# A change to a kernel

A Trainium2 kernel in raw Bass. Each change is traced through the code before it is run; then its result is given, and at the end why.

## The inputs

From the reference program:

~~~python
D_MODEL = 1024
BATCH = 1
SEQ = 1024
DEPTH = 1
HEAD_DIM = 64
NSA_HEADS = 4
NSA_KV_HEADS = 1
NSA_GROUP = NSA_HEADS // NSA_KV_HEADS
CMP_BLOCK = 32
CMP_STRIDE = 16
SEL_BLOCK = 32
SEL_TOPK = 4
WINDOW = 512
FORCE_SCORE = 1.0e4
S5_WIDTH = 256
S5_GROUP = 16
S5_GROUPS = S5_WIDTH // S5_GROUP
S5_STATE = 64
SB_HEADS = 4
D_FF = 2048
CONV_WIDTH = 3
Q_BLOCK = 128
NORM_EPS = 1e-6
NEG_INF = -1e30
N_BRANCHES = 3
NSA_Q = NSA_HEADS * HEAD_DIM
NSA_KV = NSA_KV_HEADS * HEAD_DIM
SB_WIDTH = SB_HEADS * HEAD_DIM
OFF_NSA_Q = 0
OFF_CMP = OFF_NSA_Q + NSA_Q
OFF_SEL = OFF_CMP + 2 * NSA_KV
OFF_WIN = OFF_SEL + 2 * NSA_KV
OFF_NSA_G = OFF_WIN + 2 * NSA_KV
OFF_S5 = OFF_NSA_G + NSA_HEADS * 3
OFF_SB = OFF_S5 + S5_WIDTH
OFF_MG = OFF_SB + 3 * SB_WIDTH
IN_COLS = OFF_MG + N_BRANCHES * D_MODEL
kernel_name = 'hybrid_nsa_s5_stickbreak_convffn'
~~~

The reference program's inputs, by name, type and shape:

~~~text
x: float32 [1, 1024, 1024]
norm_mix: float32 [1, 1024]
w_in: float32 [1, 1024, 4748]
nsa_q_gain: float32 [1, 64]
nsa_k_gain: float32 [1, 3, 64]
cmp_pe: float32 [1, 32, 64]
cmp_wk: float32 [1, 1, 32, 64, 64]
cmp_wv: float32 [1, 1, 32, 64, 64]
s5_a_re: float32 [1, 16, 64]
s5_a_im: float32 [1, 16, 64]
s5_log_dt: float32 [1, 16]
s5_b_re: float32 [1, 16, 64, 16]
s5_b_im: float32 [1, 16, 64, 16]
s5_c_re: float32 [1, 16, 16, 64]
s5_c_im: float32 [1, 16, 16, 64]
s5_d: float32 [1, 16, 16]
s5_w_glu: float32 [1, 256, 256]
w_br_nsa: float32 [1, 256, 1024]
w_br_s5: float32 [1, 256, 1024]
w_br_sb: float32 [1, 256, 1024]
w_out: float32 [1, 1024, 1024]
norm_ffn: float32 [1, 1024]
w_up: float32 [1, 1024, 4096]
conv_w: float32 [1, 3, 4096]
conv_b: float32 [1, 4096]
w_down: float32 [1, 2048, 1024]
~~~

## The kernel

This version passes the check below. Parts that the changes do not touch are left out, as marked.

~~~python
from contextlib import ExitStack
import concourse.bass as bass
from concourse import mybir
F32 = mybir.dt.float32
F32R = mybir.dt.float32r
BF16 = mybir.dt.bfloat16
I32 = mybir.dt.int32
ALU = mybir.AluOpType
ACT = mybir.ActivationFunctionType
AX = mybir.AxisListType
P = 128
D = 1024
L = 1024
KC = D // P
TB = L // P
HALF = 512
HD = 64
NH = 4
# ... lines 19 to 36 left out
PANELS = [("col", OFF_S5), ("col", OFF_S5 + P)]
# ... lines 38 to 41 left out
P_NSAPROJ = len(PANELS)
# ... lines 43 to 49 left out
P_OUT = len(PANELS)
PANELS += [("out", (g, i)) for g in range(2) for i in range(4)]
NP = len(PANELS)
SLOT = 1280
def merge_panel(q):
    if q < 8:
        return P_S5MERGE + q if q < 2 else P_NSAPROJ + 6 + q - 2
    return (P_SBMERGE if q < 16 else P_NSAMERGE) + q % 8
def program(nc, x, norm_mix, w_in, nsa_q_gain, nsa_k_gain, cmp_pe, cmp_wk, cmp_wv,
# ... lines 59 to 61 left out
    with ctx:
        def sb(name, shape, dt=F32, at=ctx):
            return at.enter_context(nc.sbuf_tensor(name, shape, dt))
        def sem(name):
            return ctx.enter_context(nc.semaphore(name))
        ps = ctx.enter_context(nc.psum_tensor("ps", [P, 8, HALF], F32))
# ... lines 68 to 70 left out
        wh = sb("wh", [P, 2, SLOT], F32R)
        wl = sb("wl", [P, 2, SLOT], F32R)
# ... lines 73 to 86 left out
        gain1 = sb("gain1", [P, KC])
# ... lines 88 to 97 left out
        merged = sb("merged", [P, 8, L], at=mix)
# ... lines 99 to 103 left out
        br_h = sb("br_h", [P, 2, L], F32R, at=branch)
        br_l = sb("br_l", [P, 2, L], F32R, at=branch)
# ... lines 106 to 117 left out
        s5w = merged[:, :, :].rearrange("p a n -> p (a n)")
# ... lines 119 to 179 left out
        stat = [a3(3784 + 128 * i, 128).rearrange("p (h c) -> p h c", h=NH) for i in range(2)]
# ... lines 181 to 184 left out
        gateT = merged[0:12, 6, :]
        kcn, kcsq = a3(3656, HD)[0:N_CMP], a3(3720, HD)[0:N_CMP]
        oacc = mixT[:, :, :].rearrange("p c l -> p (c l)").rearrange("p (n x) -> p n x", n=TB)
        th_s5, th_nsa = merged[:, 7, :], kvcT
        sems = {}
        def S(name):
            if name not in sems:
                sems[name] = sem(name)
            return sems[name]
# ... lines 194 to 208 left out
            prod_after.append(n)
        def prod_before(p):
            return prod_after[p - 1] if p else 0
        landed, per_slot = [], [0, 0]
        for p, (kind, arg) in enumerate(PANELS):
            per_slot[p % 2] += 32 if kind == "merge" else 16
            landed.append(per_slot[p % 2])
        block = ctx.enter_context(nc.Block())
        def blocks(br, n):
            return list(range(max(0, n - 4), n + 1)) if br == "win" else list(range(n + 1))
        BLOCKS = [(n, br, kb) for n in range(TB) for br in ("win", "sel") for kb in blocks(br, n)]
        NBL = len(BLOCKS)
        last_of = {(n, br): c for c, (n, br, kb) in enumerate(BLOCKS)}
        def max_units(n):
            return [("max", n, br, h, gr) for br in ("win", "sel") for h in range(NH)
                    for gr in range((len(blocks(br, n)) + 3) // 4)]
        FILLS = 120
# ... lines 226 to 235 stand in the diff
            for i in range(nb):
                PLAN.append(("st", c))
                now = mx[len(mx) * i // (nb - 1):len(mx) * (i + 1) // (nb - 1)] if i < nb - 1 else []
                if i == nb - 1 and n + 1 < TB:
                    now = [("stat", n + 1)]
                PLAN += now[:1]
                if c >= 2:
                    PLAN.append(("pv", c - 2))
                PLAN += now[1:2]
                PLAN += [("o", m) for m in range(TB) if last_of[(m, "sel")] + 4 == c]
                PLAN += rest[len(rest) * c // NBL:len(rest) * (c + 1) // NBL]
                PLAN += now[2:]
                c += 1
        PLAN += [("pv", NBL - 2), ("pv", NBL - 1)]
        PLAN += [("o", m) for m in range(TB) if last_of[(m, "sel")] + 4 >= NBL]
        t6, t6_dve, t6_act = {}, {}, {}
        for op in PLAN:
            if op[0] in ("max", "stat", "o"):
                t6[op] = len(t6)
                t6_act[op] = op[1] if op[0] == "stat" else sum(o[0] == "stat" for o in t6_act)
# ... lines 256 to 264 left out
        def _(eng):
            for t in range(TB):
                eng.dma_start(merged[:, t, :], x[0, t * P:(t + 1) * P, :]).then_inc(S(f"x_in{t}"), 16)
# ... lines 268 to 293 left out
            load(gain1[:, :], norm_mix[0].rearrange("(c p) -> p c", p=P), "gain_in")
            for p, (kind, arg) in enumerate(PANELS):
                if p >= 2:
                    eng.wait_ge(S("w_split"), p - 1)
# ... lines 298 to 327 left out
                if p == P_NSAPROJ:
# ... lines 329 to 331 left out
                if p == P_OUT + 1:
                    eng.wait_ge(S("mT_lo"), KC)
                    for hf in range(2):
                        eng.dma_start(merged[:, 4 * hf:4 * hf + 4, :],
# ... lines 336 to 341 left out
            for k in range(2):
                eng.wait_ge(S("w_split"), NP - 1 + k)
                load_up(0, k)
            eng.wait_ge(S("x2_part"), 16)
            for hf in range(2):
                eng.dma_start(x2_dram[hf * HALF:(hf + 1) * HALF, :].rearrange("(t p) d -> p t d", p=P),
                              merged[:, 4 * hf:4 * hf + 4, :]).then_inc(S("x2_saved"), 16)
# ... lines 349 to 375 left out
        def _(eng):
# ... lines 377 to 392 left out
            def split(p, n, s_in, v_in, s_hi, s_lo):
                eng.wait_ge(s_in, v_in)
                eng.tensor_tensor(wh[:, p, 0:n], raw[:, p, 0:n], zero1[:, 0:1].broadcast_to((P, n)),
                                  ALU.add).then_inc(s_hi[0], 1)
                eng.wait_ge(*s_hi)
                eng.tensor_tensor(wl[:, p, 0:n], raw[:, p, 0:n], wh[:, p, 0:n].bitcast(F32),
                                  ALU.subtract).then_inc(s_lo, 1)
            def split_panel(p):
                if p >= 2:
                    eng.wait_ge(S("prod"), prod_after[p - 2] + (p == 2))
                split(p % 2, n_elem(PANELS[p][0]), S(f"w_in{p % 2}"), landed[p], (S("w_hi"), p + 1), S("w_split"))
# ... lines 404 to 429 left out
            for p in range(2, P_NSAPROJ):
                split_panel(p)
            def s5_part(part, e):
                if part == "in":
                    eng.wait_ge(S("bu_read"), e + 1)
                    eng.tensor_tensor(zin[0], tm[0], tm[1], ALU.add)
                    eng.tensor_tensor(zin[1], tm[2], tm[3], ALU.subtract).then_inc(S("zin_ready"), 1)
                elif part == "out":
                    eng.wait_ge(S("rotated"), e + 1 - S5_ALONE)
                    eng.wait_ge(S("s5_out"), e - 1)
                    eng.tensor_tensor(sst[e % 2][0], tm[0], tm[1], ALU.subtract)
                    eng.tensor_tensor(sst[e % 2][1], tm[2], tm[3], ALU.add).then_inc(S("state_ready"), 1)
# ... lines 442 to 450 left out
                nxt = lacc[c >= C_LAST][(u + 1) % 2]
                if c0:
                    eng.memset(nxt[:, 0:c0], 0.0)
                if u == 0:
                    ins = eng.tensor_copy(nxt[:, c0:HALF], a[:, c0:HALF])
                else:
                    ins = eng.tensor_tensor(nxt[:, c0:HALF], lacc[c >= C_LAST][u % 2][:, c0:HALF], a[:, c0:HALF], ALU.add)
                ins.then_inc(S("lacc_ready"), 1)
                eng.wait_ge(S("lacc_ready"), c + 1 - g)
            for c in range(0, C_LAST, 2):
                s5_part(*PARTS[c])
                sb_sum(c)
                sb_sum(c + 1)
                s5_part(*PARTS[c + 1])
            for c in range(C_LAST, NS):
                if c == C_LAST + 1:
                    eng.wait_ge(S("glu_ps"), 4)
# ... lines 468 to 477 stand in the diff
            select(kwinT[64:96, :], [[0, L]], ALU.not_equal, 1.0, -1, 1)
            then(eng.iota(kselT[64:65, :], pattern=[[1, L]], base=0, channel_multiplier=0,
                          allow_small_or_imprecise_dtypes=True))
            then(eng.iota(kwinT[64:65, :], pattern=[[1, L]], base=0, channel_multiplier=0,
                          allow_small_or_imprecise_dtypes=True))
            then(eng.memset(kselT[96:P, :], 1.0))
            select(kselT[96:P, :], [[1, L]], ALU.is_ge, 0.0, 0, -32)
            select(kselT[96:P, :], [[-1, L]], ALU.is_ge, 0.0, 31, 32)
            then(eng.memset(php, 0.0))
            for i in range(4):
                then(eng.memset(score[:, :, 32 + i:33 + i], -2.0 - i))
                then(eng.memset(tomark[:, :, 4 + i:5 + i], -2.0 - i))
            for i in range(2):
                then(eng.memset(stat[i], 0.0))
                for h in range(NH):
                    then(eng.memset(stat[i][:, h, 0:1], SLOPES[h]))
            eng.wait_ge(S("kT_ps"), 4)
            then(eng.memset(kv_tok[:, :, 128:129], 1.0))
            then(eng.memset(kv_tok[:, :, 191:192], 1.0))
            then(eng.iota(kcmpT[64:65, 0:N_CMP], pattern=[[16, N_CMP]], base=31, channel_multiplier=0,
                          allow_small_or_imprecise_dtypes=True))
            eng.wait_ge(S("cmp_done"), 2)
            then(eng.memset(qT[64:P, :, :, :], 0.0))
            for h in range(NH):
# ... lines 502 to 508 stand in the diff
                split(k, 1024, S(f"up_in{k}"), 16, (S("up_hi"), k + 1), S("up_split"))
            with eng.Fori(1, 16) as j:
                for k in range(2):
                    eng.wait_ge(S("up_done"), 2 * j + (k - 1))
                    split(k, 1024, S(f"up_in{k}"), 16 * j + 16, (S("up_hi"), 2 * j + (k + 1)), S("up_split"))
            for d in range(16):
                if d < 2:
                    eng.wait_ge(S("up_done"), 31 + d)
                else:
                    dn_consumed(eng, d - 2)
                split(d % 2, 1024, S(f"dn_in{d % 2}"), 16 * (d // 2 + 1), (S("dn_hi"), d + 1), S("dn_split"))
        @block.tensor
        def _(eng):
            mm = eng.matmul
            def mm3(out_, ah, al, bh, bl, first, last):
                mm(out_, ah, bh, start=first, stop=False, skip_group_check=True)
                mm(out_, ah, bl, start=False, stop=False, skip_group_check=True)
                return mm(out_, al, bh, start=False, stop=last, skip_group_check=True)
            def norm_transposes(tag, hf):
                eng.wait_ge(S("ident_ready"), 1)
                for c in range(KC):
# ... lines 530 to 535 stand in the diff
                        ins = eng.transpose(ps[:, n_bank(g), k * P:(k + 1) * P],
                                            xn[t % 6][:, c * P:(c + 1) * P], ident[:, :])
                    ins.then_inc(S(tag + "ps"), 1)
            def panel_ready(p):
                eng.wait_ge(S("w_split"), p + 1)
            def col_half(p, hf, bank, part=None):
                s = p % 2
                for kc in range(KC) if part is None else (2 * part, 2 * part + 1):
                    w = slice(kc * P, (kc + 1) * P)
                    t = slice(hf * HALF, (hf + 1) * HALF)
                    ins = mm3(ps[:, bank, :], wh[:, s, w], wl[:, s, w], hTh[:, kc, t], hTl[:, kc, t],
                              kc == 0, kc == KC - 1)
                if part in (None, 3):
                    ins.then_inc(S("prod"), 1)
            def row_panels(p, bank_free):
                for i in range(2):
                    panel_ready(p + i)
                    s = (p + i) % 2
                    for b in range(4):
                        if i == 0:
                            bank_free(b)
                        for r in range(2):
                            tb = 2 * b + r
                            for k in range(4):
# ... lines 560 to 562 left out
                                ins = mm3(ps[:, b, r * 256:(r + 1) * 256], hTh[:, kc, t], hTl[:, kc, t],
                                          wh[:, s, w], wl[:, s, w], kc == 0 and r == 0, kc == KC - 1)
                        if i == 1:
                            ins.then_inc(S("prod"), 1)
                    if i == 0:
                        ins.then_inc(S("prod"), 1)
            def merge_piece(q, piece):
# ... lines 570 to 582 left out
                for hf in range(2):
                    if q == 0:
                        eng.wait_ge(S("glu_sig"), 4)
                    elif q == 16:
                        eng.wait_ge(S("br_read"), 32)
                        eng.wait_ge(S("on_read"), 2 * TB)
                    else:
                        eng.wait_ge(S("br_read"), 2 * (q - 1) + hf + 1)
                    for k in range(2):
                        w = slice(1024 + k * P, 1024 + (k + 1) * P)
                        t = slice(hf * HALF, (hf + 1) * HALF)
                        ins = mm3(ps[:, b0 + 2 + hf, :], wh[:, s, w], wl[:, s, w], br_h[:, k, t], br_l[:, k, t],
                                  k == 0, k == 1)
                    ins.then_inc(S("prod"), 1)
            for hf in range(2):
                norm_transposes("n1", hf)
# ... lines 599 to 612 left out
            def s5_in(e):
# ... lines 614 to 618 left out
                if j == 0:
                    eng.wait_ge(S("main_free"), m + 2 * hf + 1)
# ... lines 621 to 637 left out
            for e in range(S5_ALONE + 1):
                s5_in(e)
                if e in (1, 2, 3, 4):
                    p = 1 + e
                    panel_ready(p)
                    for hf in range(2):
                        m = 2 * p + hf
                        eng.wait_ge(S("main_free"), max(4, m - 3))
                        col_half(p, hf, m % 4)
                if e == 5:
                    row_panels(6, lambda b: eng.wait_ge(S("main_free"), 9 + b))
                if e:
                    s5_out(e - 1)
            def sb_z(c):
                g, h, q, kb, c0, first, last = STEPS[c]
                r = slice(64 * (h % 2), 64 * (h % 2) + 64)
                if c == 0:
                    eng.wait_ge(S("main_free"), 16)
# ... lines 656 to 663 left out
                         start=False, stop=True, skip_group_check=True)
                if not first:
                    eng.wait_ge(S("lacc_ready"), c - g)
                    k = (4 * q + 3 - kb) % 2
                    ins = mm(ps[:, c % 3, c0:HALF], minus1[:, :], lacc[c >= C_LAST][k][:, c0:HALF],
                             start=False, stop=True, skip_group_check=True)
                ins.then_inc(S("r_ready"), 1)
            def sb_pv(c):
                g, h, q, kb, c0, first, last = STEPS[c]
                eng.wait_ge(S("w_ready"), c + 1)
                if first and g >= 2:
                    eng.wait_ge(S("o_read"), g - 1)
                mm(ps[64 * (h % 2):64 * (h % 2) + 64, 3, c0:HALF], vS[:, kb, h * HD:(h + 1) * HD],
                   wt[c >= C_LAST][c % 2][:, c0:HALF], start=first, stop=last, skip_group_check=True).then_inc(S("pv_done"), 1)
            eng.wait_ge(S("consts"), 1)
            def s5_part(part, e):
                if part == "in" and e > S5_ALONE:
                    s5_out(e - 1)
# ... lines 682 to 693 stand in the diff
                s5_part(*parts[1])
                if c < NS:
                    sb_r(c)
                for q, piece in pieces:
                    merge_piece(q, piece)
            for c in range(0, C_LAST, 2):
                sb_pair(c, PARTS[c:c + 2])
            s5_out(15)
            sb_pair(C_LAST)
            eng.wait_ge(S("wglu_in"), 16)
            for k in range(4):
                oc, hf = k // 2, k % 2
                eng.wait_ge(S("yg_ready"), 4)
                for kc in range(2):
                    ins = mm(ps[:, 4 + k, :], wglu[:, kc * 256 + oc * P:kc * 256 + (oc + 1) * P],
                             mixT[:, kc, hf * HALF:(hf + 1) * HALF], start=kc == 0, stop=kc == 1)
                ins.then_inc(S("glu_ps"), 1)
            for c in range(C_LAST + 2, NS + 4, 2):
                sb_pair(c, pieces=MERGE_AT(c) + MERGE_AT(c + 1))
            p = P_NSAPROJ
# ... lines 714 to 717 left out
            def q_bank(b):
                if b < 2:
                    eng.wait_ge(S("main_free"), 17 + b)
# ... lines 721 to 723 left out
            row_panels(p + 3, lambda b: eng.wait_ge(S("main_free"), 19 + b))
            panel_ready(p + 5)
            for hf in range(2):
                eng.wait_ge(S("main_free"), 23 + hf)
                for kc in range(KC):
                    w = slice(kc * 12, kc * 12 + 12)
                    t = slice(hf * HALF, (hf + 1) * HALF)
                    ins = mm3(ps[0:12, hf, :], wh[:, (p + 5) % 2, w], wl[:, (p + 5) % 2, w],
                              hTh[:, kc, t], hTl[:, kc, t], kc == 0, kc == KC - 1)
                ins.then_inc(S("prod"), 1)
# ... lines 734 to 741 left out
            eng.wait_ge(S("br_read"), 8)
# ... lines 743 to 749 left out
            for b in range(2):
# ... lines 751 to 753 left out
                else:
                    eng.wait_ge(S("main_free"), 24)
# ... lines 756 to 759 left out
            eng.wait_ge(S("main_free"), 25)
            eng.transpose(ps[0:HD, 2, 0:N_CMP], kcn, ident[0:N_CMP, 0:N_CMP]
                          ).then_inc(S("kcmpT_ps"), 1)
            def fill(k):
                q, r = 4 + k // 10, k % 10
                p = merge_panel(q)
                if r < 8:
                    hf = r // 4
                    if r == 0:
                        panel_ready(p)
                    if r % 4 == 0:
                        if q == 4:
                            eng.wait_ge(S("cmp_read"), 1 + hf)
                        else:
                            eng.wait_ge(S("th_done"), 2 * (q - 1) + hf + 1)
                    col_half(p, hf, hf, r % 4)
                    return
                hf = r - 8
                if q == 8 and hf == 0:
                    eng.wait_ge(S("br_ready"), 4)
# ... lines 780 to 790 stand in the diff
                if t6_dve[op]:
                    eng.wait_ge(S("t6_read"), t6_dve[op])
                if t6_act[op]:
                    eng.wait_ge(S("stat_read"), t6_act[op])
            def x_free(i):
                if i < 2:
                    eng.wait_ge(S("cs_read"), 2)
                elif i - 2 in (4, 9):
                    eng.wait_ge(S("mk_read"), 1 + (i - 2) // 9)
                else:
                    eng.wait_ge(S("pcT_read"), i - 1 - (i > 6))
            eng.wait_ge(S("q_normed"), 1)
            eng.wait_ge(S("kT_read"), 4)
            for op in PLAN:
                kind, n = op[0], op[1]
                if kind == "fill":
                    fill(n)
                elif kind == "q":
# ... lines 809 to 818 left out
                        eng.wait_ge(S("q_even"), 4)
                        eng.wait_ge(S("q_odd"), 4)
                    for m in range(4 * n, 4 * n + 4):
                        for h in range(NH):
                            c0 = (m % 2) * NB + h * N_CMP
                            ins = mm(ps[:, 4 + m // 2, c0:c0 + N_CMP], qT[0:HD + 1, m, h, :],
                                     kcmpT[0:HD + 1, 0:N_CMP], start=True, stop=True, skip_group_check=True)
                    ins.then_inc(S("cs_fill"), 1)
                elif kind == "pc":
                    i = n + n // 4
                    eng.wait_ge(S("pc_ready"), n // 4 + 1)
                    x_free(i)
                    for h in range(NH):
                        ins = eng.transpose(ps[0:N_CMP, 4 + i % 2, h * P:(h + 1) * P], pcmp[:, n % 4, h, :],
                                            ident[:, :])
                    ins.then_inc(S("pc_fill"), 1)
                elif kind == "pvc":
                    eng.wait_ge(S("pcT_read"), n + 1)
# ... lines 837 to 843 stand in the diff
                                 vcmp[0:N_CMP, 0:HD], start=True, stop=True, skip_group_check=True)
                    ins.then_inc(S("pvc_done"), 1)
                elif kind == "mk":
                    i = 4 + 5 * n
                    eng.wait_ge(S("mask_ready"), n + 1)
                    x_free(i)
                    for m in range(4):
                        ins = mm(ps[96:P, 4 + i % 2, m * P:(m + 1) * P], mbias[:, m, :], ident[:, :],
                                 start=True, stop=True, skip_group_check=True)
                    ins.then_inc(S("mk_fill"), 1)
                elif kind == "max":
                    br, h, gr = op[2:]
                    kb = blocks(br, n)
                    part = kb[4 * gr:4 * gr + 4]
                    kT, rows = (kselT, P) if br == "sel" else (kwinT, HD + 1)
                    if t6[op] == 0:
                        eng.wait_ge(S("cs_read"), 4)
                    else:
# ... lines 862 to 874 left out
                elif kind == "stat":
# ... lines 876 to 878 left out
                    for h in range(NH):
                        ins = mm(ps[64:96, 6, h * P:(h + 1) * P], stat[n % 2][:, h, :], ident[:, :],
# ... lines 881 to 927 left out
            for g in range(2):
                for i in range(4):
                    p = P_OUT + 4 * g + i
                    s = p % 2
                    panel_ready(p)
                    for tb in range(TB):
                        if i == 0:
                            if g:
                                eng.wait_ge(S("x2_part"), tb + 1)
                            elif tb < 2:
                                eng.wait_ge(S("th_done"), 47 + tb)
                            elif tb < 4:
                                eng.wait_ge(S("br_read"), 45 + tb)
                            else:
                                eng.wait_ge(S("t6_read"), len(t6) - TB)
                                eng.wait_ge(S("on_read"), 2 * TB)
                                eng.wait_ge(S("st_exp"), NBL)
                        for k in range(2):
                            kc = 2 * i + k
                            eng.wait_ge(S("mT_lo"), kc + 1)
                            t = slice(tb * P, (tb + 1) * P)
                            w = slice(k * HALF, (k + 1) * HALF)
                            ins = mm3(ps[:, tb, :], hTh[:, kc, t], hTl[:, kc, t], wh[:, s, w], wl[:, s, w],
                                      kc == 0, kc == KC - 1)
                        if i == 3:
# ... lines 953 to 959 stand in the diff
                for k in range(2):
                    eng.wait_ge(S("up_split"), 4 * jj + (2 * u + k + 1))
                    if not peeled:
                        eng.wait_ge(S("up_read"), 4 * jj + (2 * u + k - 3))
                    for hf in range(2):
                        if peeled:
                            eng.wait_ge(S("n2lo"), 16 if u or hf or k else 12)
                        for kc in range(KC):
                            w = slice(kc * P, (kc + 1) * P)
                            t = slice(hf * HALF, (hf + 1) * HALF)
                            ins = mm3(ps[:, 4 * u + 2 * k + hf, :], wh[:, k, w], wl[:, k, w],
                                      hTh[:, kc, t], hTl[:, kc, t], kc == 0, kc == KC - 1)
                    ins.then_inc(S("up_done"), 1)
            for u in range(2):
                up_pair(0, u, True)
            with eng.Fori(1, 8) as jj:
                for u in range(2):
                    up_pair(jj, u, False)
            for d in range(16):
                g, i = d // 8, d % 8
                eng.wait_ge(S("dn_split"), d + 1)
                for tb in range(TB):
# ... lines 982 to 986 left out
                    for k in range(2):
# ... lines 988 to 992 left out
                        ins = mm3(ps[:, tb, :], hTh[:, cg % 8, t], hTl[:, cg % 8, t],
                                  wh[:, d % 2, w], wl[:, d % 2, w], cg % 16 == 0, cg % 16 == 15)
# ... lines 995 to 999 left out
        def _(eng):
# ... lines 1001 to 1004 left out
                eng.wait_ge(S("act_seq"), seq[0])
            def norm_tiles(tag, source_ready):
                for tb in range(TB + 1):
                    if tb < TB:
                        source_ready(tb)
                        if tb >= 6:
                            eng.wait_ge(S(tag + "ps"), 8)
                        eng.activation(xn[tb % 6], merged[:, tb, :], ACT.Square,
                                       accum_out=rowss[:, 0, tb:tb + 1]).then_inc(S(tag + "ss"), 1)
                    if tb:
                        eng.wait_ge(S(tag + "ms"), tb)
                        eng.activation(rowss[:, 1, tb - 1:tb], rowss[:, 1, tb - 1:tb], ACT.Sqrt
                                       ).then_inc(S(tag + "rt"), 1)
            def norm_high(tag, gain, hf):
                for g in range(hf * KC, hf * KC + KC):
                    c = g % KC
                    eng.wait_ge(S(tag + "ps"), g + 1)
# ... lines 1022 to 1031 stand in the diff
            eng.activation(sm(14), sm(5), ACT.Tanh, scale=0.5).then_inc(S("s5_tanh"), 1)
            norm_high("n1", gain1, 1)
            def merge_gate(q, hf):
                p = merge_panel(q)
                th = th_s5 if q < 7 else th_nsa
                eng.wait_ge(S("prod"), prod_before(p) + hf + 1)
                if 1 <= q <= 8:
                    eng.wait_ge(S("br_read"), 2 * (q - 1) + hf + 1)
                elif q > 8:
                    eng.wait_ge(S("merge_done"), 2 * (q - 9) + hf + 1)
                eng.activation(th[:, hf * HALF:(hf + 1) * HALF], ps[:, hf + (4 if q < 4 else 0), :], ACT.Tanh, scale=0.5
                               ).then_inc(S("th_done"), 1)
            def sb_logs(cs):
                for f in range(3):
                    for c in cs:
                        c0 = STEPS[c][4]
                        a = zl[c >= C_LAST][c % 2][:, c0:HALF]
                        if f == 0:
# ... lines 1050 to 1088 left out
            eng.wait_ge(S("prod"), prod_after[P_NSAPROJ + 5])
# ... lines 1090 to 1097 left out
            for op in PLAN:
# ... lines 1099 to 1106 left out
                elif kind == "half":
# ... lines 1108 to 1117 left out
                elif kind == "stat":
# ... lines 1119 to 1131 left out
            eng.wait_ge(S("prod"), prod_after[P_OUT - 1])
            for j in range(KC):
                eng.wait_ge(S("merge_done"), 16 + 2 * j + 2)
                eng.activation(hTh[:, j, :], merged[:, j, :], ACT.Copy, scale=0.5).then_inc(S("mT_hi"), 1)
            norm_tiles("n2", lambda tb: eng.wait_ge(S("x2_part"), TB + tb + 1))
            norm_high("n2", gain2, 0)
            norm_high("n2", gain2, 1)
# ... lines 1139 to 1155 left out
                for u in range(2):
                    ffn_pair(jj, u, False)
            for cg in range(32):
                if cg >= 8:
                    dn_consumed(eng, cg // 2 - 4)
                else:
                    eng.wait_ge(S("act_done"), cg + 1)
                    eng.wait_ge(S("up_done"), 32)
                if cg == 8:
                    eng.wait_ge(S("act_done"), 16)
                eng.activation(hTh[:, cg % 8, :], act[:, cg % 16, :], ACT.Copy).then_inc(S("dn_hi_x"), 1)
        @block.vector
        def _(eng):
            seq = [0]
            tt, ts, stt = eng.tensor_tensor, eng.tensor_scalar, eng.scalar_tensor_tensor
            def then(ins):
                seq[0] += 1
                ins.then_inc(S("dve_seq"), 1)
# ... lines 1174 to 1182 stand in the diff
                    if tb:
                        t = tb - 1
                        eng.wait_ge(S(tag + "rt"), t + 1)
                        then(eng.reciprocal(rowss[:, 2, t:t + 1], rowss[:, 1, t:t + 1]))
                        ts(xn[t % 6], merged[:, t, :], rowss[:, 2, t:t + 1], None, ALU.mult
                           ).then_inc(S(tag + "xn"), 1)
            def norm_low(tag, gain, hf):
                for g in range(hf * KC, hf * KC + KC):
                    c = g % KC
                    t = slice(hf * HALF, (hf + 1) * HALF)
                    eng.wait_ge(S(tag + "hi"), g + 1)
                    stt(hTl[:, c, t], ps[:, n_bank(g), :], gain[:, c:c + 1], hTh[:, c, t].bitcast(F32),
                        ALU.mult, ALU.subtract).then_inc(S(tag + "lo"), 1)
            def split_mixT(after):
                eng.wait_ge(S("prod"), after)
                for k in range(2):
                    then(eng.tensor_copy(br_h[:, k, :], mixT[:, k, :]))
# ... lines 1200 to 1205 stand in the diff
            tt(sm(5), sm(4), sm(0), ALU.mult)
            then(tt(sm(6), sm(4), sm(1), ALU.mult))
            then(ts(sm(7), sm(6), 1.0 / TWO_PI, MAGIC, ALU.mult, ALU.add))
            ts(small[:, 217:218], small[:, 216:217], -1.0, 1.0, ALU.mult, ALU.add)
            then(ts(sm(7), sm(7), MAGIC, None, ALU.subtract))
            for part in (PI_A, PI_B, PI_C):
                then(stt(sm(6), sm(7), -part, sm(6), ALU.mult, ALU.add))
            then(ts(sm(8), sm(6), 0.5, None, ALU.mult))
# ... lines 1214 to 1220 stand in the diff
            tt(er(0, 1), sm(12), sm(13), ALU.mult)
            then(ts(sm(10), sm(14), -1.0, 1.0, ALU.mult, ALU.add))
            ts(sm(19), sm(19), -2.0, None, ALU.mult)
            ts(er(0, 1), er(0, 1), 2.0, None, ALU.mult)
            then(eng.reciprocal(sm(11), sm(10)))
            ts(er(0, 0), sm(19), 1.0, None, ALU.add)
            then(stt(sm(15), sm(14), 2.0, sm(11), ALU.mult, ALU.mult))
            ts(sm(16), sm(15), 1.0, None, ALU.add)
            then(tt(sm(20), sm(15), er(0, 0), ALU.mult))
            tt(sm(20), sm(20), sm(19), ALU.add)
            tt(sm(21), sm(16), er(0, 1), ALU.mult)
            tt(sm(10), sm(0), sm(0), ALU.mult)
            then(tt(sm(11), sm(1), sm(1), ALU.mult))
            then(tt(sm(10), sm(10), sm(11), ALU.add))
            then(eng.reciprocal(sm(22), sm(10)))
            tt(sm(23), sm(20), sm(0), ALU.mult)
            tt(sm(24), sm(21), sm(1), ALU.mult)
# ... lines 1238 to 1264 left out
            def evac(m, value):
                eng.wait_ge(S("prod"), value)
# ... lines 1267 to 1283 left out
                ins.then_inc(S("main_free"), 1)
            norm_low("n1", gain1, 1)
# ... lines 1286 to 1368 left out
            for e in range(S5_ALONE):
# ... lines 1370 to 1377 left out
                if e == 5:
                    for b in range(4):
                        evac(12 + b, prod_before(7) + b + 1)
            def s5_glu():
                eng.wait_ge(S("pv_done"), C_LAST)
                for k in range(4):
                    oc, hf = k // 2, k % 2
                    t = slice(hf * HALF, (hf + 1) * HALF)
                    eng.wait_ge(S("glu_sig"), k + 1)
                    then(tt(tm[k], tm[k], mixT[:, oc, t], ALU.mult))
                    then(eng.tensor_copy(br_h[:, oc, t], tm[k]))
                    ins = tt(br_l[:, oc, t], tm[k], br_h[:, oc, t].bitcast(F32), ALU.subtract)
                    if hf:
                        ins.then_inc(S("br_ready"), 1)
                eng.tensor_copy(mixT[:, 0, :], qS[:, 0, :])
                then(eng.tensor_copy(mixT[:, 1, 0:HALF], qS[:, 1, 0:HALF]))
            def merge(q, halves=(0, 1)):
                p = merge_panel(q)
# ... lines 1396 to 1402 stand in the diff
                    stt(dst, th[:, t], 1.0, ps[:, bank, :], ALU.add, ALU.mult).then_inc(S("br_read"), 1)
                    if q >= 8:
                        eng.wait_ge(S("br_read"), 2 * q + hf + 1)
                        tt(merged[:, q % 8, t], merged[:, q % 8, t], th[:, t], ALU.add
                           ).then_inc(S("merge_done"), 1)
            eng.wait_ge(S("consts"), 1)
            def sb_softplus(c):
                g, h, q, kb, c0, first, last = STEPS[c]
                a = sp[c >= C_LAST][c % 2]
                eng.wait_ge(S("l_ready"), c + 1)
                if c >= 2:
                    eng.wait_ge(S("r_ready"), c - 1)
                    if not STEPS[c - 2][6]:
                        eng.wait_ge(S("lacc_ready"), c - 1 - STEPS[c - 2][0])
                ins = stt(a[:, c0:HALF], ps[:, c % 3, c0:HALF], 0.0, zl[c >= C_LAST][c % 2][:, c0:HALF], ALU.max, ALU.add)
                if kb >= 4 * q:
                    then(ins)
                    ins = tt(a[:, c0:c0 + P], a[:, c0:c0 + P], strict[:, :], ALU.mult)
# ... lines 1421 to 1438 left out
            def s5_part(part, e):
                if part == "tables":
                    s5_tables(e // 2, range(5, 9))
                elif part == "tables2":
                    s5_tables(e // 2, range(9, 10))
                elif part == "in":
                    s5_rotate_in(e)
                elif part == "scan":
                    s5_scan(e)
                elif part == "out":
                    s5_rotate_out(e)
                    if e in (7, 8, 15):
                        s5_y(e - 1)
            def sb_pair(c, parts=(("", 0), ("", 0))):
                s5_part(*parts[0])
# ... lines 1454 to 1456 left out
                s5_part(*parts[1])
# ... lines 1458 to 1472 left out
            for m in range(16, 26):
                p = P_NSAPROJ
                evac(m, [prod_before(p) + m - 15, prod_before(p + 2) + m - 17, prod_before(p + 4) + m - 21]
                     [0 if m < 18 else 1 if m < 22 else 2])
                if m == 17:
                    eng.wait_ge(S("const_in"), 16 * 9)
                    eng.wait_ge(S("main_free"), 18)
# ... lines 1480 to 1488 left out
            eng.wait_ge(S("main_free"), 26)
# ... lines 1490 to 1567 left out
            def head_max(op):
# ... lines 1569 to 1572 left out
                dst = stat[n % 2][:, h, 1 + b:2 + b] if n < 4 else pmax[:, gr, h, b:b + 1]
                eng.tensor_reduce(dst, ps[:, 6, 0:w], AX.X, ALU.max, negate=True).then_inc(S("t6_read"), 1)
                if n >= 4 and op == max_units(n)[-1]:
                    eng.wait_ge(S("t6_read"), t6_dve[op] + 1)
                    tt(stat[n % 2][:, :, 1:3], pmax[:, 0], pmax[:, 1], ALU.min).then_inc(S("stat_ready"), 1)
# ... lines 1578 to 1590 left out
            for op in PLAN:
# ... lines 1592 to 1601 left out
                elif kind == "half":
                    compressed(n)
                elif kind == "pvc":
# ... lines 1605 to 1609 left out
                elif kind == "mk":
# ... lines 1611 to 1619 left out
                    if n == last_of[(m, br)]:
                        if m == 0 and br == "win":
                            eng.wait_ge(S("cmp_out"), TB)
                        branch_out(m, br)
                elif kind == "o":
                    eng.wait_ge(S("t6_fill"), t6[op] + 1)
                    eng.tensor_copy(oacc[:, n, :], ps[:, 6, 0:256]).then_inc(S("t6_read"), 1)
            eng.wait_ge(S("t6_read"), len(t6) - TB)
            eng.wait_ge(S("prod"), prod_after[P_SBMERGE + 7])
            for k in range(2):
                src = oacc.rearrange("p n (c q) -> p c n q", c=2)[:, k]
                dst = [b[:, k, :].rearrange("p (n q) -> p n q", n=TB) for b in (br_h, br_l)]
                then(eng.tensor_copy(dst[0], src))
                tt(dst[1], src, dst[0].bitcast(F32), ALU.subtract).then_inc(S("br_ready"), 1)
            for q in range(16, 24):
                merge(q)
            for j in range(KC):
                eng.wait_ge(S("mT_hi"), j + 1)
# ... lines 1638 to 1649 stand in the diff
                j = 2 * jj + u
                buf = conv[:, u, k, :]
                src = ps[:, 4 * u + 2 * k:4 * u + 2 * k + 2, :].rearrange("p a b -> p (a b)")
                eng.wait_ge(S("tap2"), 4 * jj + (2 * u + k + 1))
                stt(buf[:, 1:L], src[:, 0:L - 1], convw[:, 1, bass.ds(j + 16 * k, 1)], buf[:, 1:L],
                    ALU.mult, ALU.add).then_inc(S("tap1"), 1)
                eng.wait_ge(S("tap1"), 4 * jj + (2 * u + k + 1))
                stt(buf[:, 2:L], src[:, 0:L - 2], convw[:, 0, bass.ds(j + 16 * k, 1)], buf[:, 2:L],
                    ALU.mult, ALU.add).then_inc(S("up_read"), 1)
            def ffn_pair(jj, u):
                for k in range(2):
                    taps(jj, u, k)
                eng.wait_ge(S("up_read"), 4 * jj + (2 * u + 2))
                eng.wait_ge(S("gelu_done"), 2 * jj + (u + 1))
                tt(act[:, bass.ds(2 * jj + u, 1), :].rearrange("p a b -> p (a b)"), conv[:, u, 0, :], conv[:, u, 1, :],
                   ALU.mult).then_inc(S("act_done"), 1)
            eng.wait_ge(S("x2_saved"), 32)
            with eng.Fori(0, 8) as jj:
# ... lines 1668 to 1704 left out
~~~

## The check

Each version is built for the chip and then run in the instruction-level simulator with its race detector on. The run must end, and the outputs must be finite and agree with the reference within bounds. A version can fail by a data race, a semaphore race, a deadlock, NaN or inf, wrong values, a read of memory that it has not written, or a refusal by the build. The simulator fills memory that was never written with NaN and refuses most reads of bytes that still belong to an earlier tile.

## Change 1, to the kernel above

~~~diff
--- before.py
+++ after.py
@@ -226,10 +226,10 @@
         fills = [("fill", k) for k in range(FILLS)]
         PLAN = fills[0:4] + [("q", n) for n in range(TB)] + fills[4:14] + [("cs", 0), ("cs", 1), ("half", 0)] + fills[14:40]
         PLAN += [("split", 0), ("pc", 0), ("pc", 1), ("pvc", 0), ("pc", 2), ("pvc", 1), ("pc", 3), ("pvc", 2)]
-        PLAN += fills[40:42] + [("mk", 0), ("pvc", 3), ("half", 1)] + fills[42:50]
+        PLAN += fills[40:42] + [("mk", 0), ("pvc", 3), ("half", 1)] + fills[42:54]
         PLAN += [("pc", 4), ("pc", 5), ("pvc", 4), ("pc", 6), ("pvc", 5), ("pc", 7), ("pvc", 6), ("pvc", 7)]
-        PLAN += fills[50:56] + [("mk", 1)] + max_units(0) + fills[56:57] + [("stat", 0)] + fills[57:58]
-        rest, c = fills[58:], 0
+        PLAN += fills[54:59] + [("mk", 1)] + max_units(0) + fills[59:60] + [("stat", 0)] + fills[60:61]
+        rest, c = fills[61:], 0
         for n in range(TB):
             nb = len(blocks("win", n)) + len(blocks("sel", n))
             mx = max_units(n + 1) if n + 1 < TB else []
@@ -468,10 +468,10 @@
                 sb_sum(c)
                 if c == NS - 2:
                     split_panel(P_NSAPROJ)
-            for p in range(P_NSAPROJ + 1, P_NSAPROJ + 8):
+            for p in range(P_NSAPROJ + 1, P_NSAPROJ + 10):
                 split_panel(p)
             eng.wait_ge(S("normed"), 1)
-            eng.wait_ge(S("w_split"), P_NSAPROJ + 8)
+            eng.wait_ge(S("w_split"), P_NSAPROJ + 10)
             then(eng.memset(kselT[64:P, :], 0.0))
             then(eng.memset(kwinT[64:96, :], 0.0))
             select(kselT[64:96, :], [[0, L]], ALU.not_equal, 1.0, -2, 1)
@@ -502,7 +502,7 @@
                 then(eng.memset(qT[64:65, :, h, :], SLOPES[h]))
             eng.memset(zero1[:, :], 0.0).then_inc(S("nsa_consts"), 1)
             eng.wait_ge(S("nsa_consts"), 1)
-            for p in range(P_NSAPROJ + 8, NP):
+            for p in range(P_NSAPROJ + 10, NP):
                 split_panel(p)
             for k in range(2):
                 eng.wait_ge(S("prod"), prod_after[NP - 2 + k])
@@ -530,6 +530,8 @@
                     g = hf * KC + c
                     if g >= 8:
                         eng.wait_ge(S(tag + "lo"), g - 3)
+                    elif tag == "n2":
+                        eng.wait_ge(S("x2_part"), TB + g + 1)
                     for k in range(4):
                         t = 4 * hf + k
                         eng.wait_ge(S(tag + "xn"), t + 1)
@@ -682,12 +684,12 @@
                 elif part == "scan" and e < 15:
                     s5_in(e + 1)
             def sb_pair(c, parts=(("", 0), ("", 0)), pieces=()):
-                s5_part(*parts[0])
                 for i in (c, c + 1):
                     if i < NS:
                         sb_z(i)
                 if 1 <= c <= NS:
                     sb_r(c - 1)
+                s5_part(*parts[0])
                 for i in (c - 3, c - 2):
                     if 0 <= i < NS:
                         sb_pv(i)
@@ -780,11 +782,11 @@
                 if q == 4 and hf == 0:
                     eng.wait_ge(S("kcmp_read"), 1)
                 else:
-                    eng.wait_ge(S("br_read"), 2 * q + hf)
+                    eng.wait_ge(S("br_read"), 2 * q + (hf if q >= 8 else hf - 1))
                 for k in range(2):
                     w = slice(1024 + k * P, 1024 + (k + 1) * P)
                     t = slice(hf * HALF, (hf + 1) * HALF)
-                    ins = mm3(ps[:, 2, :], wh[:, p % 2, w], wl[:, p % 2, w], br_h[:, k, t], br_l[:, k, t],
+                    ins = mm3(ps[:, 2 if q >= 8 else 2 + hf, :], wh[:, p % 2, w], wl[:, p % 2, w], br_h[:, k, t], br_l[:, k, t],
                               k == 0, k == 1)
                 ins.then_inc(S("prod"), 1)
             def t6_free(op):
@@ -837,7 +839,7 @@
                     if n:
                         eng.wait_ge(S("cmp_out"), n)
                     else:
-                        eng.wait_ge(S("main_free"), 26)
+                        eng.wait_ge(S("br_read"), 16)
                     for h in range(NH):
                         c0 = h * HD
                         ins = mm(ps[:, 3, c0:c0 + HD], pcT[n % 2][0:N_CMP, h * P:(h + 1) * P],
@@ -953,7 +955,6 @@
                             ins.then_inc(S("prod"), 1)
                     if i < 3:
                         ins.then_inc(S("prod"), 1)
-            eng.wait_ge(S("x2_part"), 16)
             norm_transposes("n2", 0)
             norm_transposes("n2", 1)
             def up_pair(jj, u, peeled):
@@ -1022,10 +1023,10 @@
                     eng.activation(hTh[:, c, hf * HALF:(hf + 1) * HALF], ps[:, n_bank(g), :], ACT.Copy,
                                    scale=gain[:, c:c + 1]).then_inc(S(tag + "hi"), 1)
             norm_tiles("n1", lambda tb: eng.wait_ge(S(f"x_in{tb}"), 16))
+            eng.wait_ge(S("gain_in"), 16)
+            norm_high("n1", gain1, 0)
             eng.wait_ge(S("s5_in"), 16 * 9)
             eng.activation(sm(4), sm(2), ACT.Exp).then_inc(S("s5_dt"), 1)
-            eng.wait_ge(S("gain_in"), 16)
-            norm_high("n1", gain1, 0)
             eng.wait_ge(S("s5_angles"), 1)
             eng.activation(sm(12), sm(8), ACT.Sin)
             eng.activation(sm(13), sm(9), ACT.Sin).then_inc(S("s5_sin"), 1)
@@ -1174,9 +1175,10 @@
                 eng.wait_ge(S("dve_seq"), seq[0])
             def over(ap, shape):
                 return ap.broadcast_to(shape)
-            def norm_tiles(tag):
+            def norm_tiles(tag, before=lambda tb: None):
                 for tb in range(TB + 1):
                     if tb < TB:
+                        before(tb)
                         eng.wait_ge(S(tag + "ss"), tb + 1)
                         ts(rowss[:, 1, tb:tb + 1], rowss[:, 0, tb:tb + 1], 1.0 / D, EPS, ALU.mult, ALU.add
                            ).then_inc(S(tag + "ms"), 1)
@@ -1200,6 +1202,7 @@
                     tt(br_l[:, k, :], mixT[:, k, :], br_h[:, k, :].bitcast(F32), ALU.subtract
                        ).then_inc(S("br_ready"), 1)
             norm_tiles("n1")
+            norm_low("n1", gain1, 0)
             eng.wait_ge(S("s5_dt"), 1)
             eng.wait_ge(S("row_even"), 1)
             eng.tensor_reduce(small[:, 216:217], row_even, AX.X, ALU.add)
@@ -1214,7 +1217,6 @@
             then(ts(sm(10), sm(8), -1.0, None, ALU.mult))
             then(tt(sm(10), sm(10), sm(8), ALU.min))
             ts(sm(9), sm(10), TWO_PI / 4, None, ALU.add).then_inc(S("s5_angles"), 1)
-            norm_low("n1", gain1, 0)
             eng.wait_ge(S("s5_sin"), 1)
             eng.wait_ge(S("s5_tanh"), 1)
             tt(sm(19), sm(12), sm(12), ALU.mult)
@@ -1396,7 +1398,7 @@
                 th = th_s5 if q < 7 else th_nsa
                 for hf in halves:
                     t = slice(hf * HALF, (hf + 1) * HALF)
-                    bank = 2 if 4 <= q < 16 else 6 + hf if q < 4 else 2 + hf
+                    bank = 2 if 8 <= q < 16 else 6 + hf if q < 4 else 2 + hf
                     eng.wait_ge(S("th_done"), 2 * q + hf + 1)
                     eng.wait_ge(S("prod"), prod_before(p) + hf + 3)
                     dst = merged[:, q % 8, t] if q < 8 else th[:, t]
@@ -1638,12 +1640,15 @@
                 stt(hTl[:, j, :], merged[:, j, :], 0.5, hTh[:, j, :].bitcast(F32), ALU.mult, ALU.subtract
                     ).then_inc(S("mT_lo"), 1)
             eng.wait_ge(S("x_again"), 32)
-            for g in range(2):
-                for tb in range(TB):
-                    eng.wait_ge(S("prod"), prod_before(P_OUT + 4 * g + 3) + tb + 1)
-                    a = merged[:, tb, g * HALF:(g + 1) * HALF]
-                    tt(a, a, ps[:, tb, :], ALU.add).then_inc(S("x2_part"), 1)
-            norm_tiles("n2")
+            def x2_part(g, tb):
+                eng.wait_ge(S("prod"), prod_before(P_OUT + 4 * g + 3) + tb + 1)
+                a = merged[:, tb, g * HALF:(g + 1) * HALF]
+                tt(a, a, ps[:, tb, :], ALU.add).then_inc(S("x2_part"), 1)
+            for tb in range(TB):
+                x2_part(0, tb)
+            x2_part(1, 0)
+            x2_part(1, 1)
+            norm_tiles("n2", lambda tb: x2_part(1, tb + 2) if tb + 2 < TB else None)
             norm_low("n2", gain2, 0)
             norm_low("n2", gain2, 1)
             def taps(jj, u, k):
~~~

### Trace

1. The diff, in order.
 - PLAN: `fills[42:54]` replaces `[42:50]`, later groups become `[54:59]`, `[59:60]`, `[60:61]`, and `rest = fills[61:]`.
 - Pool: panels `P_NSAPROJ+8` and `+9` are split before the constants; the `w_split` wait and the later range move by 2.
 - `norm_transposes`: "n2" with g < 8 waits `x2_part >= TB+g+1`; the blanket wait for 16 is removed.
 - Tensor `sb_pair`: `s5_part(*parts[0])` moves after `sb_z` and `sb_r(c-1)`.
 - `fill` values: q 4..7 use bank `2+hf` and, except q=4 half 0, wait `br_read 2q+hf-1`. `merge` follows on DVE.
 - `pvc` 0 waits `br_read 16` instead of `main_free 26`.
 - ACT and DVE: `norm_high`/`norm_low` of n1 half 0 move ahead of the S5 scalar work.
 - DVE: `x2_part(1, tb)` is interleaved with `norm_tiles("n2")`.

2. PLAN. The slices 42:54, 54:59, 59:60, 60:61, 61: cover each index once, in order. Fill 50 is q=9, r=0: it needs its panel split, whose slot predecessor is q=7, finished at fill 39. It waits `th_done 17`, the gate of q=8 half 0 from fills 40..43. Fill 54 waits `th_done 18`, from fills 44..47. ACT's gate for q=9 half 0 waits `merge_done 1`, the merge of q=8 half 0, whose value is fill 48. Fill 60 (q=10, r=0) waits `th_done 19`, from fills 50..53. Each need points to an earlier entry.

3. Pool splits. Panels +6, +7, +8, +9 are q=2, 3, 4, 5. `split_panel(+9)` waits `prod_after[+7]`, so Pool now waits for q=3's products before making its constants. Could q=3 need Pool's constants? The value of q=3 needs `br_read` 5 and 6, DVE's merges of q=2. Pool exports the printed setup through `nsa_consts`, which comes after `eng.wait_ge(S("kT_ps"), 4)`. The tensor engine passes `eng.wait_ge(S("br_read"), 8)` at line 742, ahead of the later NSA transposes; the `kT_ps` producer itself is in left-out lines, but its natural place is after that wait. A DVE wait on `nsa_consts` before merging q=2 would then already have blocked the old order. No cycle appears.

4. The slots: +8 reuses +6's slot after `prod_after[+6]`, and +9 reuses +7's. The loader waits `w_split p-1`, met by Pool's preceding splits. The next range starts at +10, so none is split twice or skipped, and the `w_split` numbers stay consecutive.

5. Value banks. Tensor writes bank 2 for half 0 and 3 for half 1 when q is 4..7; DVE's `bank` yields the same, and 2 for q 8..15 on both sides. For q=5: half 0 waits `br_read 9`, the read of (4,0) in bank 2; half 1 waits 10, the read of (4,1) in bank 3. For q=7: 13 and 14, the reads of (6,0) and (6,1). For q=8: half 0 waits 16, past (7,0) at 15; half 1 waits 17.

6. First use of bank 3: q=4 half 1 waits only `br_read 8`. Who used bank 3 last? `row_panels(p + 3)` with b=3, evacuated as m=25, `main_free 26`. The 8th `br_read` belongs to merge(3). Its products are issued after those row panels, which themselves need DVE's evacuations from the loop over m 16..25, so DVE cannot merge q=2 or 3 before that loop is past the needed evacuations. DVE is strict FIFO by the Trainium skill's TensorE page, and the printed `main_free 26` wait follows the loop. The bank of the "q" operations is in left-out lines; the old `pvc` 0 guard for bank 3 was just `main_free 26`, and "cs" waits `q_even`/`q_odd` before banks 4..7, which fits those banks for "q".

7. `pvc` 0 writes bank 3 after `br_read 16`, the read of (7,1). That read belongs to fill 39, before "split" and `pvc` 0 in PLAN. DVE's exact place for it is left out; if it stands at the fill, no wait points forward. The count also follows `main_free 26`, so the dropped guard is implied.

8. The `sb_pair` move. At c=0, `sb_z` waits `main_free 16`, which DVE supplies at e==5 of its `S5_ALONE` loop, before any PARTS entry. Later, does `sb_r(c-1)` need something DVE or Pool makes only after tensor's parts[0]? Its printed wait is `lacc_ready` for the preceding sum, `sb_sum(c-2)`, in Pool's preceding pair. If it also waits for DVE's softplus, DVE may first pass its own parts[0]. Tensor's "scan" e issues `s5_in(e+1)`, which DVE needs at "in" e+1. Tensor's "in" e issues `s5_out(e-1)`, used by `s5_y` at "out" e, or by Pool's `s5_out` wait at a later "out". The consumer is a different, later part than the producer. PARTS itself is left out, but with the scan between in and out, a same-part dependency does not arise. The stick-breaking matmuls use banks 0..3; the S5 bank lines are not printed.

9. The n1 move. ACT: `gain_in`, `norm_high` half 0, then Exp. DVE: `norm_low` half 0 needs `n1hi` 1..8, now before `s5_dt`. The transposes g 0..7 have no `lo` wait, so `n1ps` 1..8 needs only `ident_ready` and `xn` 1..4. DVE then waits `s5_dt`, issues `s5_angles`, and ACT runs Sin. No circle. `gain1` is ordered to DVE through `n1hi`. The one open point is whether `hTl` overlays `row_even`, declared in left-out lines.

10. The n2 tail. DVE issues `x2_part(0,0..7)`, `(1,0)`, `(1,1)`, count 10; then tile tb issues (1,tb+2), count reaching 16 at tb=5. ACT's Square for tile tb waits `TB+tb+1`: 9 for tile 0, 14 for tile 5 (issued at tb=3), 16 for tile 7. ACT tile 6 also waits `n2ps 8`. Transpose g=7 needs `x2_part 16` (DVE tb=5) and `n2xn 4` (DVE tb=4), both before DVE waits for tile 6's `ss 7`. No deadlock.

11. Is bank g drained when transpose g writes it? `TB+g+1` proves the read of `ps[:, g, :]` is done. That needs `n_bank(g) = g` for g < 8; its definition is left out. Groups 0..7 have no reuse wait in n1, so eight distinct banks; `lo >= g-3` for g >= 8 frees index g-4, so groups 8..15 reuse the last four. Identity fits: n1's projections use banks 0..3 early.

12. Data in n2. DVE's `ts(xn...)` reads `merged[:, t, :]` after `n2rt t+1`, which ACT raises after its `x2_part` wait, so the read after DVE's own add has a semaphore chain. Could ACT's `norm_high` overwrite `hTh` under the output matmuls? It waits `n2ps`, raised by transposes issued after all of them, and the TensorE page states MATMULs complete in program order. The store to `x2_dram` still waits 16.

13. No fault found. Riskiest is the transpose into bank g while DVE still adds from higher banks, closed by `eng.wait_ge(S("x2_part"), TB + g + 1)`. The residue is hidden lines: PARTS, `n_bank`, `row_even`. The forecast is a pass.

Verdict before the run: it passes the check (chance of passing: 82 in 100).

### Result

The version passed the check.

## Why change 1 passed

A near version deadlocked:

~~~text
DeadlockException: Deadlock detected!
simulate(): machine quiescent with 20 timeline(s) still parked — deadlock:
  core 0 I-11007: parked on SemWait { wait: SyncWait { sync_type: semaphore, id: 229, ant_name: Some("n2ss"), wait_mode: sem_ge_imm, wait_value: Some(7), wait_reg: None }, receive_overhead_ns: 7 }
  core 0 I-11275: parked on SemWait { wait: SyncWait { sync_type: semaphore, id: 151, ant_name: Some("up_done"), wait_mode: sem_ge_reg, wait_value: None, wait_reg: Some("Pool_tmp_941") }, receive_overhead_ns: 8 }
[cut]
~~~

From that version to this one:

~~~diff
--- before.py
+++ after.py
@@ -1647,5 +1647,7 @@
             for tb in range(TB):
                 x2_part(0, tb)
-            norm_tiles("n2", lambda tb: x2_part(1, tb))
+            x2_part(1, 0)
+            x2_part(1, 1)
+            norm_tiles("n2", lambda tb: x2_part(1, tb + 2) if tb + 2 < TB else None)
             norm_low("n2", gain2, 0)
             norm_low("n2", gain2, 1)
~~~

The change splits the second-half adds between the output matmuls and the `n2` normalisation, so three engines now wait on each other. ACT's Square for tile 6 waits `eng.wait_ge(S(tag + "ps"), 8)`, because `xn` has six buffers. The eighth increment comes from transpose g=7, which waits `eng.wait_ge(S("x2_part"), TB + g + 1)`, that is 16. So DVE must issue its sixteenth add, `x2_part(1, 7)`, before it waits for `n2ss` 7.

The line that keeps this right is `norm_tiles("n2", lambda tb: x2_part(1, tb + 2) if tb + 2 < TB else None)`, with parts (1, 0) and (1, 1) issued first. The count is 10 before the loop and reaches 16 at tb=5, ahead of tile 6's wait. `n2xn` 4, which transpose g=7 also needs, comes at tb=4.

The near version used `x2_part(1, tb)`. At tb=6 the count was only 15, and DVE then waited for `n2ss` 7 with the sixteenth add still behind that wait in its queue. That is I-11007, parked on `n2ss` with value 7; that it is the DVE wait is likely, as the message names no engine. I-11275 on `up_done` is likely downstream.

The rule is in the code's waits, with in-order DVE and ACT queues from the TensorE page.

On a chip. No chip run of this version is shown, and a pass in the simulator leaves that open.

The trace in hindsight. The forecast was right. Step 10 decided it: it counted `x2_part` to 16 at tb=5, found `n2xn` 4 at tb=4, and placed both "before DVE waits for tile 6's `ss 7`". The near version breaks exactly this order.

Step 13 named the bank reuse as the riskiest access; the near run shows the tighter margin was in step 10.

Steps 3, 6, 7, 8, 9 and 11 rested in part on left-out lines: the `kT_ps` producer, the banks of the "q" operations and of S5, DVE's merge positions, `PARTS`, the `row_even` overlay and `n_bank`. The pass settles, for the simulator only, that no deadlock or detected race followed from them.

To carry over. When adds are interleaved with a normalisation loop whose later tiles wait for transposes of all the adds, count that the last add is issued before the first wait that depends on those transposes.
